# A change to a kernel

A Trainium2 kernel in raw Bass. Each change is traced through the code before it is run; then its result is given, and at the end why.

## The inputs

From the reference program:

~~~python
D_MODEL = 1024
BATCH = 1
SEQ = 256
DEPTH = 1
HEAD_DIM = 64
DIL_GROUPS = ((128, 1), (512, 4), (2048, 16))
A_HEADS_PER_GROUP = 4
A_HEADS = A_HEADS_PER_GROUP * len(DIL_GROUPS)
A_OUT = A_HEADS_PER_GROUP * HEAD_DIM
B_HEADS = 4
B_V_DIM = 2 * HEAD_DIM
B_OUT = B_HEADS * B_V_DIM
C_HEADS = 4
C_OUT = C_HEADS * HEAD_DIM
IDX_HEADS = 8
IDX_DIM = 64
TOPK_MAX = 256
D_FF = 2816
NUM_BUCKETS = 32
MAX_DISTANCE = 2048
BIAS_HEADS = A_HEADS + B_HEADS + C_HEADS
Q_BLOCK = 128
RMS_EPS = 1e-6
A_QKV_COLS = 3 * A_HEADS * HEAD_DIM
B_QK_COLS = 4 * B_HEADS * HEAD_DIM
B_V_COLS = B_HEADS * B_V_DIM
C_COLS = C_HEADS * HEAD_DIM + 2 * HEAD_DIM
IDX_COLS = IDX_HEADS * IDX_DIM + IDX_DIM + IDX_HEADS
GATE_COLS = 3 * D_MODEL
N_IN = A_QKV_COLS + B_QK_COLS + B_V_COLS + C_COLS + IDX_COLS + GATE_COLS
DEPTH_2 = 2
MEM_LEN = 256
MLA_HEADS = 8
MLA_NOPE = 64
MLA_ROPE = 32
MLA_V = 64
MLA_Q_RANK = 384
MLA_KV_RANK = 256
ROPE_BASE = 10000.0
NSA_HEADS = 8
NSA_KV_HEADS = 2
NSA_DH = 64
def setup_inputs(seed=0):
    out = dict(first_inputs(seed))
    for name, value in second_inputs(seed + 1).items():
        if name != "x":
            out[name + "_2"] = value
    return out
def setup_inputs(seed=0):
    import zlib
    import numpy as np
    out = dict(_drawn_inputs(seed))
    spreads = {}
    factors = {'diff_lambda': 6.145,
     'ffn2_norm': 3.001,
     'ln_in_g_2': 2.715,
     'ln_mem_g_2': 8.0,
     'ln_mem_b_2': 5.563,
     'mla_cq_g_2': 8.0,
     'mla_ckv_g_2': 8.0,
     'nsa_pe_k_2': 8.0,
     'nsa_w1_k_2': 3.304,
     'nsa_b1_k_2': 8.0,
     'nsa_w2_k_2': 3.446,
     'nsa_pe_v_2': 8.0,
     'nsa_b1_v_2': 8.0,
     'ffn_conv_b_2': 6.474}
    for name, (base, spread) in spreads.items():
        noise = np.random.default_rng([zlib.crc32(name.encode()), seed]).standard_normal(out[name].shape)
        drawn = base * np.exp(spread * noise) if base else spread * noise
        out[name] = __import__('jax').numpy.asarray(drawn.astype(out[name].dtype))
    for name, factor in factors.items():
        out[name] = (out[name] * factor).astype(out[name].dtype)
    return out
~~~

## The kernel

This version passes the check below. Parts that the changes do not touch are left out, as marked.

~~~python
import math
from contextlib import ExitStack
import numpy as np
import concourse.bass as bass
from concourse import mybir
F32 = mybir.dt.float32
ALU = mybir.AluOpType
ACT = mybir.ActivationFunctionType
AX = mybir.AxisListType
P = 128
T = 256
TT = T // P
# ... lines 13 to 15 left out
KF = DFF // P
HD = 64
# ... lines 18 to 22 left out
BIAS_HEADS = 20
# ... lines 24 to 37 left out
NC = 15
MQ = 96
W_GATES, W_QTA, W_TB, W_L, W_PTS, W_O1, W_GB = 9616, 15760, 18832, 23952, 25488, 27024, 29072
W_DUP, W_SEL, W_END = 30096, 30608, 31120
V_QM, V_KV, V_KF, V_CQT, V_CKVT, V_QTM, V_KTM, V_QTN, V_KTN = (
    3952, 5488, 7536, 9072, 9840, 10352, 12400, 14448, 16496)
V_ALIBI, V_MEMT, V_PTC, V_CWT = 18544, 20592, 22640, 23664
V_CW, V_CG = 22640, 22896
V_XQT, V_XKT, V_XV, V_HT = 0, 2048, 4096, 6144
RING = 4
SLOT = 4096
DOWN1, DOWN2 = (4, 4, 4, 4, 4, 2), (3, 3, 3, 3, 3, 3, 4)
FIRST_PANELS = [2] * 11 + [1] * 6 + [1] * 16 + [1] * 3 + [1] * 2 + [2] * 11 + [1] * 7
LAYER_PANELS = [1] * 4 + [1] * 2 + [1] * 2 + [1] * 2 + [1] * 4 + [1] * 2 + [1] * 2 + [2] * 11 + [1] * 7
N_FIRST, N_LAYER = len(FIRST_PANELS), len(LAYER_PANELS)
assert N_FIRST % RING == 0 and N_LAYER % RING == 0
(P_UP1, P_DN1, P_WIN, P_BRA, P_OUT1, P_UP2, P_DN2) = (0, 11, 17, 33, 36, 38, 49)
(L_WIN, L_UQ, L_UKV, L_CMP, L_OUT, L_WK, L_WV, L_WQ, L_WO, L_UP, L_DN) = (
    N_FIRST + x for x in (0, 4, 5, 6, 8, 10, 12, 14, 16, 18, 29))
(G_UP1, G_WIN, G_BRA, G_UP2) = (0, 11, 27, 33)
G_LAYER = 26
(H_WIN, H_UQ, H_UKV, H_CMP, H_WK, H_WV, H_WQ, H_UP) = (44 + x for x in (0, 4, 6, 8, 9, 11, 13, 15))
(B_N1, B_FLIP, B_N2, B_IDX, B_A, B_B, B_C, B_O, B_Y, B_N3, B_MEM) = (0, 4, 14, 18, 21, 27, 31, 33, 37, 41, 45)
B_LAYER = 42
(E_X, E_CW, E_NSA, E_CQ, E_MLA, E_O, E_X1, E_OX, E_X2) = (49 + x for x in (0, 4, 6, 14, 18, 26, 30, 34, 38))
# ... lines 63 to 70 left out
def constants():
    p = np.arange(P)
    ident = np.eye(P, dtype=np.float32)
    flip = ident[::-1].copy()
# ... lines 75 to 82 left out
    j = np.arange(T)
# ... lines 84 to 104 left out
def at(value, per, l):
    return value if l is None else value + per * l
# ... lines 107 to 125 left out
def two_blocks_kernel(nc, a, out):
    ctx = ExitStack()
    with ctx:
        def sb(name, shape):
            return ctx.enter_context(nc.sbuf_tensor(name, shape, F32))
        def sem(name):
            return ctx.enter_context(nc.semaphore(name))
        X = sb("x_res", [P, TT, D])
        XT = sb("x_t", [P, KD, T])
        ring = sb("ring", [P, RING, SLOT])
        W = sb("work", [P, W_END])
        shared = sb("shared", [P, 800])
        idf = sb("ident_flip", [P, 2 * P])
        small = sb("small", [P, 200])
        stat = sb("stat", [P, 232])
        ident, flip = idf[:, 0:P], idf[:, P:2 * P]
        VR, RS = stat[:, 0:48], stat[:, 48:96]
        MX, NM, SM, RC = (stat[:, 96 + 32 * j:128 + 32 * j].rearrange("p (b s) -> p b s", b=4) for j in range(4))
        PS = ctx.enter_context(nc.psum_tensor("scores_psum", [P, 2048], F32))
        PT = ctx.enter_context(nc.psum_tensor("turned_psum", [P, 1024], F32))
        PO = ctx.enter_context(nc.psum_tensor("out_psum", [P, 1024], F32))
        bias_rows = nc.dram_tensor("bias_rows", [BIAS_HEADS, 384], F32, kind="Internal").ap()
        def w(o, *shape):
            n = int(np.prod(shape))
            v = W[:, o:o + n]
            if len(shape) == 2:
                v = v.rearrange("p (a b) -> p a b", a=shape[0])
            if len(shape) == 3:
                v = v.rearrange("p (a b c) -> p a b c", a=shape[0], b=shape[1])
            if len(shape) == 4:
                v = v.rearrange("p (a b c d) -> p a b c d", a=shape[0], b=shape[1], c=shape[2])
            return v
        P1 = w(0, TT, N_ATT)
        gates = w(W_GATES, TT, 3 * D)
        QTA = w(W_QTA, 12, T)
        TB = w(W_TB, BIAS_HEADS, T)
        raw_bias = w(5632, BIAS_HEADS, T)
# ... lines 163 to 165 left out
        QTI = w(W_O1, 5, T)
        EB = w(W_L, 2, 512)
        SCR = w(W_L, 3072)
        GB = w(W_GB, 2, D)
        dup = w(W_DUP, TT, 2, P)
        SEL = w(W_SEL, TT, T)
        score = w(W_GB, T)
        top8 = w(W_GB + T, 8)
        bvec = w(W_DUP, 384)
        HT1 = w(0, KF, T)
# ... lines 176 to 179 left out
        def qtb(c):
            return P1[:, 0, c * T:(c + 1) * T] if c < 6 else P1[:, 1, (c - 6) * T:(c - 5) * T]
        def qtc(c):
            return P1[:, 1, 512 + c * T:512 + (c + 1) * T]
        onehot, bmask, relb = SCR[0:BUCKETS, 0:384], SCR[0:BIAS_HEADS, 384:768], SCR[0:BUCKETS, 768:788]
        P2 = w(0, TT, N_LIN)
        QM, KV, KFU = w(V_QM, TT, 768), w(V_KV, TT, D), w(V_KF, TT, 768)
        CQT, CKVT = w(V_CQT, 3, T), w(V_CKVT, 2, T)
        QTM, KTM, QTN, KTN = w(V_QTM, 8, T), w(V_KTM, 8, T), w(V_QTN, 8, T), w(V_KTN, 8, T)
        ALIBI, MEMT = w(V_ALIBI, 8, T), w(V_MEMT, KD, T)
        PTC = w(V_PTC, 1024)
        CW = w(V_CW, 2, P)
        CG = w(V_CG, 640)
        CWT = w(V_CWT, 4, 44)
# ... lines 194 to 207 stand in the diff
        vc = NHB[0:NC, 192:320].rearrange("p (g n) -> p g n", g=2)
        zero_bias = NHB[:, 384:640]
        rt = w(W_L, 4, 256)
        ngate = NHB[:, 640:688].rearrange("p (i h) -> p i h", i=TT)
        w_loaded = [sem(f"w_loaded{s}") for s in range(RING)]
        panel_done = sem("panel_done")
        half_done = sem("half_done")
        group_free = sem("group_free")
        gate_exp = sem("gate_exp")
        conv_done = sem("conv_done")
        turned = sem("turned")
        turned_out = sem("turned_out")
        rows_ready = sem("rows_ready")
        heads_ready = sem("heads_ready")
        var_ready = sem("var_ready")
        rstd_ready = sem("rstd_ready")
        sig_in = sem("sig_in")
        sig_exp = sem("sig_exp")
        raw_ready = sem("raw_ready")
        relu_ready = sem("relu_ready")
        index_used = sem("index_used")
        scores_ready = sem("scores_ready")
        logits_ready = sem("logits_ready")
        probs_ready = sem("probs_ready")
        mixed_ready = sem("mixed_ready")
        probs_turned = sem("probs_turned")
# ... lines 234 to 239 stand in the diff
        comp_used = sem("comp_used")
        waits_alone = sem("waits_alone")
        bias_mm = sem("bias_mm")
        bias_vec = sem("bias_vec")
        c_in, x_in, g_in, d_out, h_in, s_in = (sem(x) for x in (
            "consts_in", "x_in", "gain_in", "bias_stored", "bias_in", "first_gains_in"))
        t_in, m_in, p_in, done = (sem(x) for x in ("tables_in", "mem_in", "params_in", "stored"))
# ... lines 247 to 256 left out
        def _(sp):
# ... lines 258 to 262 left out
            def free(n, l=None, more=0):
                if n >= RING or l is not None:
                    sp.wait_ge(panel_done, at(n - RING + 1, N_LAYER, l) + more)
            def load(n, parts, l=None, more=0):
                free(n, l, more)
                for dst, src in parts:
                    sp.dma_start(dst, src).then_inc(w_loaded[n % RING], 16)
            def slot(n, k, cols, at_col=0, width=None):
                v = ring[:, n % RING, 0:k * cols].rearrange("p (k c) -> p k c", k=k)
                return v[:, :, at_col:at_col + (width or cols)]
            def rows(src, k0, k):
# ... lines 274 to 288 left out
            def cols(name):
                v = a[name][0].rearrange("(k p) c -> p k c", p=P)
                return lambda c: v[:, :, bass.ds(c, 256)]
            def down(n0, name, split):
                k0 = 0
                for j, k in enumerate(split):
                    load(n0 + j, [(slot(n0 + j, k, D), rows(a[name][0], k0, k))])
                    k0 += k
            up(P_UP1, cols("ffn1_w_gate"), cols("ffn1_w_up"), 0)
            down(P_DN1, "ffn1_w_down", DOWN1)
            win = a["w_in"][0].rearrange("(k p) c -> p k c", p=P)
            with sp.Fori(0, 2) as i:
                for j in range(4):
                    n = P_WIN + j
                    load(n, [(slot(n, KD, 512), win[:, :, bass.ds(2048 * i + 512 * j, 512)])], None, 4 * i)
            load(P_WIN + 8, [(slot(P_WIN + 8, KD, 512), win[:, :, 4096:4608])])
            load(P_WIN + 9, [(slot(P_WIN + 9, KD, 512, 0, 200), win[:, :, 4608:4808])])
            for j in range(6):
                n = P_WIN + 10 + j
                load(n, [(slot(n, KD, 512), win[:, :, C_GATE + 512 * j:C_GATE + 512 * j + 512])])
            for j, (name, k) in enumerate((("w_branch_a", 2), ("w_branch_b", 4), ("w_branch_c", 2))):
                load(P_BRA + j, [(slot(P_BRA + j, k, D), rows(a[name][0], 0, k))])
            for j in range(2):
                load(P_OUT1 + j, [(slot(P_OUT1 + j, 4, D), rows(a["w_out"][0], 4 * j, 4))])
            up(P_UP2, cols("ffn2_w_gate"), cols("ffn2_w_up"), 0)
            down(P_DN2, "ffn2_w_down", DOWN2)
            def lay(name, l, k0, k, per):
                return a[name].rearrange("l (k p) c -> p (l k) c", p=P)[:, bass.ds(per * l + k0, k), :]
            with sp.Fori(0, LAYERS) as l:
                for j in range(4):
                    n, width = L_WIN + j, min(512, N_LIN - 512 * j)
                    load(n, [(slot(n, KD, 512, 0, width), lay("w_in_2", l, 0, KD, KD)[:, :, 512 * j:512 * j + width])], l)
                load(L_UQ, [(slot(L_UQ, 3, 768), lay("mla_w_uq_2", l, 0, 3, 3))], l)
# ... lines 322 to 329 stand in the diff
                    n = L_WK + j
                    load(n, [(slot(n, KD, 512), lay("xa_wkv_2", l, 0, KD, KD)[:, :, 512 * j:512 * j + 512])], l)
                for j in range(2):
                    n = L_WQ + j
                    load(n, [(slot(n, KD, 512), lay("xa_wq_2", l, 0, KD, KD)[:, :, 512 * j:512 * j + 512])], l)
                for j in range(2):
                    load(L_WO + j, [(slot(L_WO + j, 4, D), lay("xa_wo_2", l, 4 * j, 4, 8))], l)
                def lcols(c0):
                    v = a["ffn_w_up_2"].rearrange("l (k p) c -> p (l k) c", p=P)
                    return lambda c: v[:, bass.ds(KD * l, KD), bass.ds(c + c0, 256)]
                up(L_UP, lcols(DFF), lcols(0), 0, l)
                k0 = 0
                for j, k in enumerate(DOWN2):
                    load(L_DN + j, [(slot(L_DN + j, k, D), lay("ffn_w_down_2", l, k0, k, KF))], l)
# ... lines 344 to 348 left out
        def _(pool):
            def every(src):
                return bass.AP(src.tensor, src.offset, [[0, P], [1, src.shape[0]]])
            pool.dma_start(GB[:, 0, :], every(a["ffn1_norm"][0])).then_inc(g_in, 16)
            pool.dma_start(shared[:, 0:384], bass.AP(a["qk_gain"].tensor, 0, [[0, P], [1, 384]])).then_inc(s_in, 16)
            pool.dma_start(shared[:, 384:640], bass.AP(a["diff_lambda"].tensor, 0, [[0, P], [1, 256]])).then_inc(s_in, 16)
            pool.dma_start(bo_gain, bass.AP(a["diff_out_norm"].tensor, 0, [[0, P], [1, P]])).then_inc(s_in, 16)
# ... lines 356 to 358 left out
            pool.dma_start(raw_bias, bass.AP(bias_rows.tensor, 0, [[1, P], [384, BIAS_HEADS], [1, T]])).then_inc(h_in, 16)
# ... lines 360 to 373 left out
            with pool.Fori(0, LAYERS) as l:
                def row(name, n, k=0):
                    return bass.AP(a[name].tensor, 0, [[0, P], [1, n * LAYERS]])[:, bass.ds(l * n, n)]
                pool.wait_ge(rows_ready, at(14, PER_Y, l))
                alone(pool, l)
                for k, (g, b) in enumerate((("ln1_g_2", "ln1_b_2"), ("ln2_g_2", "ln2_b_2"), ("ln3_g_2", "ln3_b_2"))):
# ... lines 380 to 388 left out
                    for t in range(3):
                        pool.dma_start(W[44 * (t % 2):44 * (t % 2) + 44, V_CW + P * (t // 2):V_CW + P * (t // 2) + P],
                                       cw[bass.ds(3 * l + t, 1), :, :].rearrange("o c p -> (o c) p")).then_inc(p_in, 16)
                    pool.dma_start(W[44:88, V_CW + P:V_CW + 2 * P],
                                   cb[bass.ds(l, 1), :, :].rearrange("o c p -> (o c) p")).then_inc(p_in, 16)
                    pool.dma_start(CG[:, 0:384], row("mla_cq_g_2", 384)).then_inc(p_in, 16)
                    pool.dma_start(CG[:, 384:640], row("mla_ckv_g_2", 256)).then_inc(p_in, 16)
                    for j, s in enumerate("kv"):
                        pool.dma_start(small[:, 64 * j:64 * j + 64],
                                       a[f"nsa_w2_{s}_2"].rearrange("l p c -> (l p) c")[bass.ds(P * l, P), :]).then_inc(p_in, 16)
# ... lines 399 to 406 stand in the diff
            mm = nc.tensor.matmul
            def arrived(n, l=None, more=0):
                s, v = loaded(n)
# ... lines 410 to 414 left out
            def weight_stationary(n, g, acts, l=None, more_w=0, more_g=0):
                arrived(n, l, more_w)
                o = group(g, l, more_g)
                for c in range(4):
                    for k in range(KD):
                        last = mm(o[:, c * T:(c + 1) * T], ring[:, n % RING, k * 512 + c * P:k * 512 + (c + 1) * P],
                                  acts[:, k, :], start=(k == 0), stop=(k == KD - 1))
                last.then_inc(panel_done, 1)
            def rows_stationary(n, gs, acts, kk, pitch, width, l=None, more_w=0, more_g=0):
                arrived(n, l, more_w)
                for j, g in enumerate(gs):
                    o = group(g, l, more_g)
                    for i in range(TT):
                        for k in range(kk):
                            c = k * pitch + j * width
                            last = mm(o[:, i * 512:i * 512 + width], acts[:, k, i * P:(i + 1) * P],
                                      ring[:, n % RING, c:c + width], start=(k == 0), stop=(k == kk - 1))
                last.then_inc(panel_done, 1)
            def residual_product(n0, split, acts, l=None, needs=None):
                k0, kk = 0, sum(split)
                for j, k in enumerate(split):
                    arrived(n0 + j, l)
                    final = j == len(split) - 1
                    steps = [(i, c) for i in range(TT) for c in range(k0, k0 + k)] if final else \
                        [(i, c) for c in range(k0, k0 + k) for i in range(TT)]
                    for i, c in steps:
                        if needs and i == 0:
                            needs(c)
                        for h in range(2):
                            o = (c - k0) * D + h * 512
                            last = mm((PT, PO)[i][:, h * 512:(h + 1) * 512], acts[:, c, i * P:(i + 1) * P],
                                      ring[:, (n0 + j) % RING, o:o + 512], start=(c == 0), stop=(c == kk - 1))
# ... lines 447 to 450 left out
            def wide_product(n0, split, g0, acts, l=None, needs=None):
                halves = [group(g0, l), group(g0 + 1, l)]
                k0, kk = 0, sum(split)
                for j, k in enumerate(split):
                    arrived(n0 + j, l)
                    for c in range(k0, k0 + k):
                        if needs:
                            needs(c)
                        for h in range(2):
                            for i in range(TT):
                                o = (c - k0) * D + h * 512
                                last = mm(halves[h][:, i * 512:(i + 1) * 512], acts[:, c, i * P:(i + 1) * P],
                                          ring[:, (n0 + j) % RING, o:o + 512], start=(c == 0), stop=(c == kk - 1))
                    last.then_inc(panel_done, 1)
                    k0 += k
            def batch(b, blocks, l=None):
                if b >= 2:
                    pe.wait_ge(turned_out, at(b - 1, B_LAYER, l))
                    alone(pe, l)
                c = (b % 2) * 512
                for x in blocks:
                    rows_in, width = x.shape[0], x.shape[1]
                    last = nc.tensor.transpose(PT[0:width, c:c + rows_in], x, ident[0:rows_in, 0:rows_in])
                    c += P
                last.then_inc(turned, 1)
            def turn_rows(b0, src, ready=None, l=None):
                for i in range(TT):
                    if ready:
# ... lines 479 to 485 stand in the diff
                else:
                    alone(pe, l)
                    with pe.Fori(0, 2) as i:
                        for j in range(4):
# ... lines 490 to 495 stand in the diff
                residual_product(n_dn, split, ht, l, hidden_ready)
            def query(x, s, i):
                k, n = x["kind"], x["n"]
# ... lines 499 to 507 left out
                    r = slice(64 * s, 64 * s + 64)
                    return [(qtc(n)[r, q], qtc(2)[r, :])]
                if k == "K":
# ... lines 511 to 519 stand in the diff
                if k == "A":
                    c = C_AV + (4 * s + n) * HD
                    return P1[:, kb, c:c + HD]
                if k == "B":
# ... lines 524 to 528 left out
                if k in "SW":
                    c = (D_VS if k == "S" else D_VW) + HD * ((2 * n + s) // 4)
# ... lines 531 to 534 left out
                return XV[:, kb, (2 * n + s) * T:(2 * n + s + 1) * T]
            def attend(units, u0, l=None):
                def scores(j):
# ... lines 538 to 540 left out
                    for s in range(x["subs"]):
                        o = (u % 2) * 1024 + s * x["pitch"]
                        pairs = query(x, s, x["tile"])
                        for c, (q, k) in enumerate(pairs):
                            last = mm(PS[:, o:o + x["keys"]], q, k[:, 0:x["keys"]], start=(c == 0), stop=(c == len(pairs) - 1))
                    last.then_inc(scores_ready, 1)
                def turn(j):
# ... lines 548 to 557 left out
                    for s in range(1 if x["kind"] == "B" else x["subs"]):
                        for kb in range(x["nk"]):
                            c = s * x["keys"] + kb * P
                            kw = min(P, x["keys"])
                            last = nc.tensor.transpose(PT[0:kw, o:o + P], Lbuf[:, u % 2, c:c + kw], ident)
                            o += P
                    last.then_inc(probs_turned, 1)
                def value(j):
# ... lines 566 to 571 left out
                    dv = P if k == "B" else T if k == "X" else HD
                    blocks = [(s, kb) for s in range(1 if k == "B" else x["subs"]) for kb in range(x["nk"])]
                    for n, (s, kb) in enumerate(blocks):
                        pt = PTC[0:NC, n * P:(n + 1) * P] if k == "K" else PTS[:, u % 2, n * P:(n + 1) * P]
# ... lines 576 to 578 left out
                        last = mm(PO[:, c:c + dv], pt, values(x, s, kb), start=first, stop=final)
# ... lines 580 to 585 left out
                        turn(j - 1)
                    if 0 <= j - 2:
                        value(j - 2)
            pe.wait_ge(c_in, 64)
# ... lines 590 to 602 stand in the diff
                for j in range(4):
                    rows_stationary(P_WIN + j, [G_WIN + j], XT, KD, 512, 512, None, 16 * i, 4 * i)
            rows_stationary(P_WIN + 8, [G_WIN + 8], XT, KD, 512, 512)
            rows_stationary(P_WIN + 9, [G_WIN + 9], XT, KD, 512, 200)
# ... lines 607 to 611 left out
            def index_scores(u):
                pe.wait_ge(turned_out, B_IDX + 3)
# ... lines 614 to 616 left out
                for s in range(2):
                    r = slice(64 * s, 64 * s + 64)
                    o = s * 512
                    last = mm(PO[:, o:o + T], QTI[r, n, i * P:(i + 1) * P], QTI[r, 4, :], start=True, stop=True)
# ... lines 621 to 639 left out
            pe.wait_ge(turned_out, B_C + 2)
# ... lines 641 to 644 left out
            pe.wait_ge(turned_out, B_O + 4)
# ... lines 646 to 648 left out
            pe.wait_ge(turned_out, B_Y + 4)
            residual_product(P_OUT1, [4, 4], XT)
            turn_rows(B_N3, O1, 9)
            pe.wait_ge(turned_out, B_N3 + 4)
            network(P_UP2, G_UP2, P_DN2, DOWN2, HT1)
            pe.wait_ge(rows_ready, 14)
            turn_rows(B_MEM, mem_in)
            with pe.Fori(0, LAYERS) as l:
                turn_rows(E_X, X, 13, l)
                pe.wait_ge(turned_out, at(E_X + 4, B_LAYER, l))
                for j in range(4):
                    rows_stationary(L_WIN + j, [H_WIN + j], XT, KD, 512, min(512, N_LIN - 512 * j), l)
                pe.wait_ge(p_in, at(PARAMS, PARAMS, l))
# ... lines 662 to 664 left out
                for j in range(4):
                    batch(E_NSA + j, [P2[:, i, D_NQ + (2 * j + s) * HD:D_NQ + (2 * j + s + 1) * HD] for s in range(2) for i in range(TT)], l)
                for j, c in enumerate((D_KC, D_VC, D_KS, D_KW)):
                    batch(E_NSA + 4 + j, [P2[:, i, c + s * HD:c + (s + 1) * HD] for s in range(2) for i in range(TT)], l)
# ... lines 669 to 672 left out
                pe.wait_ge(turned_out, at(E_CQ + 4, B_LAYER, l))
                rows_stationary(L_UQ, [H_UQ, H_UQ + 1], CQT, 3, 768, 384, l)
                rows_stationary(L_UKV, [H_UKV, H_UKV + 1], CKVT, 2, D, 512, l)
                pe.wait_ge(comp_in, at(1, 1, l))
                o = group(H_CMP, l)
# ... lines 678 to 686 stand in the diff
                    src = QM if j < 4 else KFU
                    batch(E_MLA + j, [src[:, i, (2 * (j % 4) + s) * MQ:(2 * (j % 4) + s + 1) * MQ] for s in range(2) for i in range(TT)], l)
                pe.wait_ge(comp_hid, at(1, 1, l))
                mm(PO[0:HD, 0:30], w2k, hidden[:, 0:30], start=True, stop=True)
                for g in range(2):
                    last = mm(PO[0:NC, 512 + g * HD:512 + (g + 1) * HD], hidden[:, 30 + g * NC:30 + (g + 1) * NC], w2v,
                              start=True, stop=True)
                last.then_inc(comp_out, 1)
                pe.wait_ge(turned_out, at(E_MLA + 8, B_LAYER, l))
# ... lines 696 to 698 left out
                pe.wait_ge(turned_out, at(E_O + 4, B_LAYER, l))
# ... lines 700 to 705 left out
                pe.wait_ge(turned_out, at(E_X1 + 4, B_LAYER, l))
# ... lines 707 to 711 left out
                pe.wait_ge(turned_out, at(E_OX + 4, B_LAYER, l))
                residual_product(L_WO, [4, 4], XT, l)
                turn_rows(E_X2, X, 25, l)
                pe.wait_ge(turned_out, at(E_X2 + 4, B_LAYER, l))
                network(L_UP, H_UP, L_DN, DOWN2, HT2, l)
        @block.scalar
        def _(act):
# ... lines 719 to 727 left out
            def batch_out(b, dst, parts=P, l=None, cols=None, scale=1.0):
                act.wait_ge(turned, at(b + 1, B_LAYER, l))
                n = cols or int(np.prod(dst.shape[1:]))
                src = PT[0:parts, (b % 2) * 512:(b % 2) * 512 + n]
                if len(dst.shape) == 3:
                    src = src.rearrange("p (a b) -> p a b", a=dst.shape[1])
                activation(dst, src, ACT.Copy, scale=scale).then_inc(turned_out, 1)
# ... lines 735 to 738 left out
            def gate_exps(n0, g0, l=None):
                def one(n, g, more):
                    act.wait_ge(panel_done, at(n + 1, N_LAYER, l) + more)
                    if g >= 2:
                        act.wait_ge(group_free, at(g - 1, G_LAYER, l) + more)
                    activation(EB[:, g % 2, :], psum_pair(g)[:, 0:512], ACT.Exp, scale=-1.0).then_inc(gate_exp, 1)
                if n0 == 0:
                    for j in range(8):
                        one(j, j, 0)
                else:
                    with act.Fori(0, 2) as i:
                        for j in range(4):
                            one(n0 + j, g0 + j, 4 * i)
                for j in range(8, 11):
                    one(n0 + j, g0 + j, 0)
            def attend(units, u0, l=None):
# ... lines 755 to 768 left out
                def out_of_psum(j):
# ... lines 770 to 775 left out
                    if x["kind"] == "K":
                        copy(PTC[0:NC, :], PT[0:NC, :]).then_inc(probs_out, 1)
                    else:
                        o = 0 if x["wide"] else (u % 2) * 512
                        copy(PTS[:, u % 2, 0:n], PT[:, o:o + n]).then_inc(probs_out, 1)
# ... lines 781 to 786 left out
            def evacuate(n, g, dst, width, l=None, more=0):
                act.wait_ge(panel_done, at(n + 1, N_LAYER, l) + more)
                o = psum_pair(g)
                for i in range(TT):
                    last = copy(dst(i), o[:, i * 512:i * 512 + width])
# ... lines 792 to 800 stand in the diff
                for j in range(4):
                    evacuate(P_WIN + j, G_WIN + j, lambda t: P1[:, t, bass.ds(2048 * i + 512 * j, 512)], 512, None, 4 * i)
            evacuate(P_WIN + 8, G_WIN + 8, lambda t: P1[:, t, 4096:4608], 512)
            evacuate(P_WIN + 9, G_WIN + 9, lambda t: P1[:, t, 4608:4808], 200)
# ... lines 805 to 811 left out
            def index_relu(u):
# ... lines 813 to 815 left out
                activation(EB[:, u % 2, :].rearrange("p (s n) -> p s n", s=2),
                           PO[:, :].rearrange("p (s n) -> p s n", s=2)[:, :, 0:T], ACT.Relu,
# ... lines 818 to 833 left out
            for c in range(4):
                dst = P1[:, 0, 512 * c:512 * c + 512] if c < 3 else P1[:, 1, 0:512]
                batch_out(B_B + c, dst)
# ... lines 837 to 848 left out
            gate_exps(P_UP2, G_UP2)
# ... lines 850 to 852 left out
            with act.Fori(0, LAYERS) as l:
# ... lines 854 to 857 left out
                    if j == 2:
                        rstd(14, 4, l)
                for j in range(2):
                    batch_out(E_CW + j, CWT[:, 2 * j:2 * j + 2, :].rearrange("p a b -> p (a b)"), P, l)
# ... lines 862 to 867 stand in the diff
                for j in range(2):
                    evacuate(L_UQ, H_UQ + j, lambda t: QM[:, t, 384 * j:384 * j + 384], 384, l)
                for j in range(2):
                    evacuate(L_UKV, H_UKV + j, lambda t: KV[:, t, 512 * j:512 * j + 512], 512, l)
# ... lines 872 to 874 left out
                for j in range(8):
                    dst = QTM if j < 4 else KTM
                    batch_out(E_MLA + j, dst[0:MQ, 2 * (j % 4):2 * (j % 4) + 2, :], MQ, l)
                act.wait_ge(comp_out, at(1, 1, l))
                copy(kcT, PO[0:HD, 0:30].rearrange("p (g n) -> p g n", g=2))
                copy(vc, PO[0:NC, 512:640].rearrange("p (g n) -> p g n", g=2)).then_inc(comp_used, 1)
                attend(UNITS_2, U1, l)
                turned_rows(E_O, XT, l)
                def projected(n, g, scale, dst):
                    act.wait_ge(panel_done, at(n + 1, N_LAYER, l))
                    activation(dst, psum_pair(g).rearrange("p (a b) -> p a b", a=4), ACT.Copy, scale=scale).then_inc(group_free, 1)
# ... lines 886 to 891 left out
                for j in range(2):
                    projected(L_WQ + j, H_WQ + j, T ** -0.5, XQT[:, 4 * j:4 * j + 4, :])
# ... lines 894 to 907 left out
        def _(dve):
            v = nc.vector
            dr = dve.drain
            def rstd(k, n, eps, scale, l=None):
                dr()
                v.tensor_scalar(VR[:, 0:n], VR[:, 0:n], scale, eps, ALU.mult, ALU.add).then_inc(var_ready, 1)
# ... lines 914 to 924 left out
            def layer_norm(k, rows, gains, wait_gains, l=None, residual_tile=None):
                bn = SCR[:, 2048:2048 + 12].rearrange("p (h s) -> p h s", h=2)
                ag = SCR[:, 2080:2082]
                for i in range(TT):
# ... lines 929 to 940 left out
                    v.scalar_tensor_tensor(rows[:, i, :], rows[:, i, :], RS[:, 0:1], gains[:, 1, :], ALU.mult,
                                           ALU.add).then_inc(rows_ready, 1)
# ... lines 943 to 972 left out
            def network(g0, e0, ht):
                def one(g, e, chunk, more):
                    dve.wait_ge(gate_exp, e + 1 + more)
                    o = psum_pair(g)
                    silu_product(g, o[:, 0:512], o[:, 512:1024], ht, chunk)
                if g0 == 0:
                    for j in range(8):
                        one(j, j, 2 * j, 0)
                else:
                    with dve.Fori(0, 2) as i:
                        for j in range(4):
                            one(g0 + j, e0 + j, bass.ds(8 * i + 2 * j, 2), 4 * i)
                for j in range(8, 11):
                    one(g0 + j, e0 + j, 2 * j, 0)
# ... lines 987 to 1000 left out
            def attend(units, u0, l=None):
                def logits(j):
# ... lines 1003 to 1015 left out
                    elif x["kind"] == "K":
# ... lines 1017 to 1022 left out
                        v.tensor_tensor(L3, L3, MX[:, b4, :, None].to_broadcast([P, 8, NC]), ALU.subtract).then_inc(logits_ready, 1)
                        return
                    else:
                        m = 2
                        for s in range(2):
                            src = PS[:, o + s * x["pitch"]:o + s * x["pitch"] + n]
                            dst = Lbuf[:, b, s * n:(s + 1) * n]
                            if x["kind"] == "C":
                                v.tensor_tensor(dst, src, SEL[:, x["tile"], 0:n], ALU.add)
                                dr()
                                src = dst
# ... lines 1034 to 1059 left out
                def output(j):
# ... lines 1061 to 1070 left out
                    if k == "K":
                        v.tensor_tensor(RC[:, b4, :], RC[:, b4, :], ngate[:, i, 0::3], ALU.mult)
                        dr()
                        v.tensor_tensor(O1[:, i, 512:1024].rearrange("p (h e) -> p h e", h=8), o.rearrange("p (h e) -> p h e", h=8),
                                        RC[:, b4, :, None].to_broadcast([P, 8, HD]), ALU.mult).then_inc(unit_done, 1)
# ... lines 1076 to 1081 left out
                    for s in range(m):
                        c = {"A": n * HD, "C": 768 + (2 * n + s) * HD, "M": (2 * n + s) * HD, "X": (2 * n + s) * T}.get(
                            k, 512 + (2 * n + s) * HD)
                        dst = O1[:, i, c:c + dv]
# ... lines 1086 to 1100 left out
            v.tensor_tensor(bvec[0:BIAS_HEADS, :], PO[0:BIAS_HEADS, 0:384], bmask, ALU.add).then_inc(bias_vec, 1)
# ... lines 1102 to 1180 left out
            v.tensor_scalar(lam[:, 4:5], lam[:, 4:5], LAM_INIT, None, ALU.add)
# ... lines 1182 to 1187 left out
            v.tensor_reduce(VR[:, 0:8], SCR[:, 0:1024].rearrange("p (a b) -> p a b", b=P), AX.X, ALU.add)
# ... lines 1189 to 1194 left out
            for j in range(3):
                dve.wait_ge(panel_done, P_BRA + j + 1)
                for h in range(2):
                    o = psum_pair(G_BRA + 2 * j + h)
                    for i in range(TT):
                        y = O1[:, i, 512 * h:512 * h + 512]
                        dst = y if j == 0 else SCR[:, 512 * i:512 * i + 512]
                        last = v.tensor_tensor(dst, o[:, i * 512:(i + 1) * 512], gates[:, i, j * D + 512 * h:j * D + 512 * h + 512], ALU.mult)
                    last.then_inc(group_free, 1)
                    dr()
                    for i in range(TT if j else 0):
                        y = O1[:, i, 512 * h:512 * h + 512]
                        last = v.tensor_tensor(y, y, SCR[:, 512 * i:512 * i + 512], ALU.add)
                    dr()
            both_tiles()
            rms_rows(8, 2, residual(P_OUT1 + 1, 2, 1.0, 1.0))
            network(G_UP2, 11, HT1)
            dve.wait_ge(m_in, 48)
# ... lines 1213 to 1219 stand in the diff
                    for i in range(TT):
                        v.tensor_tensor_reduce(out=SCR[:, 384 * (2 * j + i):384 * (2 * j + i) + n], in0=P2[:, i, c:c + n],
                                               in1=P2[:, i, c:c + n], scale=1.0 / n, scalar=0.0, op0=ALU.mult, op1=ALU.add,
                                               accum_out=VR[:, 2 * j + i:2 * j + i + 1])
                rstd(14, 4, RMS_EPS, 1.0, l)
                for j, (c, n) in enumerate(((D_CQ, 384), (D_CKV, 256))):
                    for i in range(TT):
                        x = P2[:, i, c:c + n]
# ... lines 1228 to 1238 stand in the diff
                    c = rope[:, i, 0, None, :].to_broadcast([P, heads, 16])
                    s = rope[:, i, 1, None, :].to_broadcast([P, heads, 16])
                    t = [rt[:, j, 0:16 * heads].rearrange("p (h n) -> p h n", h=heads) for j in range(4)]
                    for dst, x, y in zip(t, (x1, x2, x1, x2), (c, s, s, c)):
                        v.tensor_tensor(dst, x, y, ALU.mult)
                    dr()
                    v.tensor_tensor(d1, t[0], t[1], ALU.subtract)
                    v.tensor_tensor(d2, t[2], t[3], ALU.add)
                    dr()
                for i in range(TT):
                    q = QM[:, i, :].rearrange("p (h e) -> p h e", e=MQ)
                    kf = KFU[:, i, :].rearrange("p (h e) -> p h e", e=MQ)
# ... lines 1251 to 1253 left out
                    v.tensor_copy(kf[:, 1:8, 64:96], kf[:, 0:1, 64:96].to_broadcast([P, 7, 32]))
                    v.tensor_copy(kf[:, :, 0:HD], KV[:, i, :].rearrange("p (h e) -> p h e", e=P)[:, :, 0:HD])
                    v.tensor_scalar(QM[:, i, :], QM[:, i, :], MQ ** -0.5, None, ALU.mult)
# ... lines 1257 to 1260 left out
                for j in range(2):
                    v.tensor_scalar(hidden[:, 30 * j:30 * j + 30], o[:, j * 512:j * 512 + 30], b1[:, j:j + 1], None, ALU.add)
# ... lines 1263 to 1265 left out
                v.tensor_scalar(cube, cube, 0.044715, 1.0, ALU.mult, ALU.add)
# ... lines 1267 to 1287 left out
                def conv(n, g, chunk, more=0):
                    dve.wait_ge(panel_done, at(n + 1, N_LAYER, l) + more)
                    o = psum_pair(g)
                    for half, first in ((0, 22), (1, 0)):
                        for c in range(2):
                            src = o[:, (2 * half + c) * T:(2 * half + c + 1) * T]
                            dst = SCR[:, 1024 + (2 * half + c) * T:1024 + (2 * half + c + 1) * T]
# ... lines 1295 to 1338 left out
~~~

## The check

Each version is built for the chip and then run in the instruction-level simulator with its race detector on. The run must end, and the outputs must be finite and agree with the reference within bounds. A version can fail by a data race, a semaphore race, a deadlock, NaN or inf, wrong values, a read of memory that it has not written, or a refusal by the build. The simulator fills memory that was never written with NaN and refuses most reads of bytes that still belong to an earlier tile. The race detector takes semaphore waits and drains, with what follows from them, as order. Queue order serves between TensorE's matmuls and transposes, except in the row-tile case below; on another engine it does not order a compute instruction's write after an earlier compute instruction's read, whatever the distance. It also counts as data races, when nothing orders them, two engines on one PSUM bank and 32-partition quadrant, reads included; two matmuls from different row tiles of one tiling mode into one bank and quadrant; and two Pool instructions in which different Q7 cores both read or both write the same 16 partitions, the cores being counted from each operand's start partition. A wait on an engine's compute instruction covers its earlier compute instructions. Most reads of SBUF or PSUM bytes last written under another tensor's name are refused, padding included.

## Change 1, to the kernel above

~~~diff
--- before.py
+++ after.py
@@ -194,14 +194,14 @@
         XQT, XKT, XV, HT2 = w(V_XQT, KD, T), w(V_XKT, KD, T), w(V_XV, TT, D), w(V_HT, KF, T)
         mem_in = w(W_GATES, TT, D)
         mem_gain = w(W_QTA, 2, D)
-        stage_c = w(V_QTM, 2, 2, 32, NC)
+        stage_c = w(V_PTC, 2, 2, 16, NC)
         causal = shared[:, 0:256]
         cmp_bias = shared[:, 256:496].rearrange("p (i h n) -> p i h n", i=TT, h=8)
         cmp_ok = shared[:, 496:736].rearrange("p (i h n) -> p i h n", i=TT, h=8)
         rope = shared[:, 736:800].rearrange("p (i c n) -> p i c n", i=TT, c=2)
         w2k, w2v = small[:, 0:64], small[:, 64:128]
         b1 = small[:, 128:130]
-        pe_t = small[0:HD, 130:194].rearrange("p (a b) -> p a b", a=2)
+        pe_t = small[:, 130:162].rearrange("p (a b) -> p a b", a=2)
         NHB = w(V_CQT, 768)
         hidden, hexp = NHB[:, 0:60], NHB[:, 64:124]
         kcT = NHB[0:HD, 128:158].rearrange("p (g n) -> p g n", g=2)
@@ -234,6 +234,7 @@
         probs_out = sem("probs_out")
         values_ready = sem("values_ready")
         unit_done = sem("unit_done")
+        shift_in = sem("shift_in")
         comp_in = sem("comp_in")
         comp_hid = sem("comp_hid")
         comp_out = sem("comp_out")
@@ -322,8 +323,7 @@
                 load(L_UKV, [(slot(L_UKV, 2, D), lay("mla_w_ukv_2", l, 0, 2, 2))], l)
                 for j, name in enumerate(("nsa_w1_k_2", "nsa_w1_v_2")):
                     n = L_CMP + j
-                    src = a[name].rearrange("l (j e) c -> e (l j) c", e=HD)[:, bass.ds(32 * l, 32), :]
-                    load(n, [(ring[0:HD, n % RING, :].rearrange("p (j c) -> p j c", j=32), src)], l)
+                    load(n, [(slot(n, 16, P), lay(name, l, 0, 16, 16))], l)
                 for j in range(2):
                     load(L_OUT + j, [(slot(L_OUT + j, 4, D), lay("w_out_2", l, 4 * j, 4, 8))], l)
                 for j in range(4):
@@ -399,8 +399,8 @@
                         pool.dma_start(b1[:, j:j + 1],
                                        a[f"nsa_b1_{s}_2"].rearrange("l (p o) -> (l p) o", o=1)[bass.ds(P * l, P), :]).then_inc(p_in, 16)
                         with nc.allow_non_contiguous_dma("32 position rows of 64, turned"):
-                            pool.dma_start(pe_t[:, j, :],
-                                           a[f"nsa_pe_{s}_2"].rearrange("l j e -> e (l j)")[:, bass.ds(32 * l, 32)]).then_inc(p_in, 16)
+                            pool.dma_start(pe_t[:, j, :], a[f"nsa_pe_{s}_2"].rearrange(
+                                "l (t o) e -> (o e) (l t)", o=2)[:, bass.ds(16 * l, 16)]).then_inc(p_in, 16)
         PARAMS = 16 * 12
         @block.tensor
         def _(pe):
@@ -479,7 +479,7 @@
                         pe.wait_ge(rows_ready, at(ready + i, PER_Y, l))
                     for h in range(2):
                         batch(b0 + 2 * i + h, [src[:, i, c * P:(c + 1) * P] for c in range(4 * h, 4 * h + 4)], l)
-            def network(n_up, g_up, n_dn, split, ht, l=None):
+            def network(n_up, g_up, n_dn, split, ht, l=None, between=None):
                 if n_up == 0:
                     for j in range(8):
                         weight_stationary(j, g_up + j, XT)
@@ -490,6 +490,8 @@
                             weight_stationary(n_up + j, g_up + j, XT, l, 32 * i, 4 * i)
                 for j in range(8, 11):
                     weight_stationary(n_up + j, g_up + j, XT, l)
+                if between:
+                    between()
                 def hidden_ready(c):
                     if c % 2 == 0:
                         pe.wait_ge(group_free, at(g_up + c // 2 + 1, G_LAYER, l))
@@ -511,9 +513,9 @@
                     return [(QTN[0:HD, s, q], kcT[:, s // 4, :])]
                 if k in "SW":
                     h = 2 * n + s
-                    return [(QTN[0:HD, h, q], KTN[0:HD, (4 if k == "S" else 6) + h // 4, :])]
+                    return [(QTN[:, h, q], KTN[:, (4 if k == "S" else 6) + h // 4, :])]
                 if k == "M":
-                    return [(QTM[0:MQ, 2 * n + s, q], KTM[0:MQ, 2 * n + s, :])]
+                    return [(QTM[:, 2 * n + s, q], KTM[:, 2 * n + s, :])]
                 return [(XQT[:, 4 * n + 2 * s + c, q], XKT[:, 4 * n + 2 * s + c, :]) for c in range(2)]
             def values(x, s, kb):
                 k, n = x["kind"], x["n"]
@@ -590,13 +592,15 @@
             mm(PO[0:BIAS_HEADS, 0:384], relb, onehot, start=True, stop=True).then_inc(bias_mm, 1)
             turn_rows(B_N1, O1, 1)
             pe.wait_ge(turned_out, B_N1 + 4)
-            pe.wait_ge(h_in, 16)
-            for c in range(10):
-                b = B_FLIP + c
-                pe.wait_ge(turned_out, b - 1)
-                mm(PT[:, (b % 2) * 512:(b % 2) * 512 + 512], flip, raw_bias[:, 2 * c:2 * c + 2, :], start=True,
-                   stop=True).then_inc(turned, 1)
-            network(P_UP1, G_UP1, P_DN1, DOWN1, HT1)
+            def bias_tables():
+                pe.wait_ge(h_in, 16)
+                for c in range(10):
+                    b = B_FLIP + c
+                    pe.wait_ge(turned_out, b - 1)
+                    mm(PT[:, (b % 2) * 512:(b % 2) * 512 + 512], flip, raw_bias[:, 2 * c:2 * c + 2, :], start=True,
+                       stop=True).then_inc(turned, 1)
+                pe.wait_ge(turned_out, B_FLIP + 10)
+            network(P_UP1, G_UP1, P_DN1, DOWN1, HT1, None, bias_tables)
             turn_rows(B_N2, O1, 3)
             pe.wait_ge(turned_out, B_N2 + 4)
             with pe.Fori(0, 2) as i:
@@ -678,9 +682,9 @@
                 for j in range(2):
                     n = L_CMP + j
                     arrived(n, l)
-                    for t in range(32):
-                        last = mm(o[:, j * 512:j * 512 + 30], ring[0:HD, n % RING, t * P:(t + 1) * P],
-                                  stage_c[0:HD, j, :, t, :], start=(t == 0), stop=(t == 31))
+                    for t in range(16):
+                        last = mm(o[:, j * 512:j * 512 + 30], ring[:, n % RING, t * P:(t + 1) * P],
+                                  stage_c[:, j, :, t, :], start=(t == 0), stop=(t == 15))
                     last.then_inc(panel_done, 1)
                 pe.wait_ge(rows_ready, at(18, PER_Y, l))
                 for j in range(8):
@@ -792,9 +796,9 @@
                 last.then_inc(group_free, 1)
             rstd_tiles(0)
             turned_rows(B_N1, XT)
+            gate_exps(P_UP1, G_UP1)
             for c in range(10):
                 batch_out(B_FLIP + c, TB[:, 2 * c:2 * c + 2, :])
-            gate_exps(P_UP1, G_UP1)
             rstd_tiles(2)
             turned_rows(B_N2, XT)
             with act.Fori(0, 2) as i:
@@ -862,6 +866,8 @@
                 for j in range(8):
                     dst = QTN if j < 4 else KTN
                     batch_out(E_NSA + j, dst[0:HD, 2 * (j % 4):2 * (j % 4) + 2, :], HD, l, scale=HD ** -0.5 if j < 4 else 1.0)
+                act.wait_ge(turned_out, at(E_NSA + 6, B_LAYER, l))
+                act.dma_start(W[HD:P, V_KTN:V_KTN + 4 * T - 1], W[0:HD, V_KTN + 1:V_KTN + 4 * T]).then_inc(shift_in, 16)
                 for j in range(3):
                     batch_out(E_CQ + j, CQT[:, j, :], P, l)
                 batch_out(E_CQ + 3, CKVT, P, l)
@@ -1213,7 +1219,10 @@
             layer_norm(10, mem_in, mem_gain, lambda: None)
             layer_norm(12, X, GB, gains_in(3), None, residual(P_DN2 + 6, 3, 0.5, 1.0))
             dve.wait_ge(t_in, 32)
+            v.memset(W[HD:P, V_QTN:V_QTN + 8 * T], 0.0)
+            v.memset(W[HD:P, V_KTN + 4 * T:V_KTN + 8 * T], 0.0)
             with dve.Fori(0, LAYERS) as l:
+                v.memset(W[MQ:P, V_QTM:V_QTM + 16 * T], 0.0)
                 dve.wait_ge(group_free, at(H_WIN + 2, G_LAYER, l))
                 dve.wait_ge(p_in, at(PARAMS, PARAMS, l))
                 for j, (c, n) in enumerate(((D_CQ, 384), (D_CKV, 256))):
@@ -1228,11 +1237,12 @@
                         v.scalar_tensor_tensor(x, x, RS[:, 2 * j + i:2 * j + i + 1], CG[:, c:c + n], ALU.mult, ALU.mult)
                 both_tiles()
                 dve.wait_ge(turned_out, at(E_NSA + 8, B_LAYER, l))
+                dve.wait_ge(shift_in, at(16, 16, l))
                 for j in range(2):
                     for g in range(2):
-                        src = W[0:HD, V_KTN + (2 * j + g) * T:V_KTN + (2 * j + g + 1) * T]
-                        win = bass.AP(src.tensor, src.offset, [list(src.ap[0]), [1, 32], [16, NC]])
-                        last = v.tensor_tensor(stage_c[0:HD, j, g, :, :], win, pe_t[:, j, :, None].to_broadcast([HD, 32, NC]), ALU.add)
+                        src = W[:, V_KTN + (2 * j + g) * T:V_KTN + (2 * j + g + 1) * T]
+                        win = bass.AP(src.tensor, src.offset, [list(src.ap[0]), [2, 16], [16, NC]])
+                        last = v.tensor_tensor(stage_c[:, j, g, :, :], win, pe_t[:, j, :, None].to_broadcast([P, 16, NC]), ALU.add)
                 last.then_inc(comp_in, 1)
                 dve.wait_ge(group_free, at(H_CMP, G_LAYER, l))
                 def rotate(x1, x2, d1, d2, i, heads):
~~~

### Trace

1. Hunks in order.
 - Views: `stage_c` goes from V_QTM (10352) to V_PTC (22640) with shape 2,2,16,15. `pe_t` becomes `small[:, 130:162]`.
 - New semaphore `shift_in`.
 - SP: compression weights load as 16 chunks of 128 rows.
 - Pool: position rows load onto 128 partitions.
 - PE `network`: a `between` hook before the down product.
 - PE `query`: S, W and M operands take all 128 partitions of QTN, KTN, QTM and KTM.
 - PE: the ten flip matmuls move into the hook.
 - PE: the compression product runs 16 steps.
 - ACT: `gate_exps(P_UP1, G_UP1)` moves ahead of the ten flip copies.
 - ACT: a DMA shifts KTN heads 0 to 3 by one column into partitions 64 to 127.
 - DVE: two memsets before the layer loop, one at its head.
 - DVE: a `shift_in` wait and a 128-partition staging add.

2. Views. `stage_c` holds 2·2·16·15 = 960 floats, 22640 to 23600. It lies over CW (22640 to 22896) and CG (22896 to 23536) and ends before CWT (23664). PE reads CW for the E_CW transposes, whose `turned_out` count is passed by DVE's wait on E_NSA + 8. DVE reads CG in the `scalar_tensor_tensor` before `both_tiles()`; that helper's body is left out, so whether it drains is not shown. PTC is written only in attention, after `comp_hid` and the MLA batches.

3. Weights. Row r of the 2048 is j·64 + e. With r = 128k + p this gives p = 64o + e and j = 2k + o. The slot holds 16·128 = 2048 of 4096 columns. `pe_t` by "l (t o) e -> (o e) (l t)" puts position 2t + o, element e on the same partition; both merges are regular (o steps 64, e steps 1; t steps 128 and 16·128 = 2048 = the l step). The DMA count stays, so PARAMS holds.

4. Staging window. Partition e reads column 2t + 16n; partition 64 + e reads the shifted copy, so column 2t + 1 + 16n. First trip: 0 and 1. Last: t = 15, n = 14 gives 254 and 255. The last shifted column read over four heads is 3·256 + 254 = 1022. The DMA writes 4·256 − 1 = 1023 columns, 0 to 1022, so nothing unwritten is read there.

5. Shift DMA. `act.wait_ge(turned_out, at(E_NSA + 6, ...))` covers batches E_NSA + 4 and + 5, which fill KTN heads 0 to 3. DVE waits `at(16, 16, l)`, that is, a full 16 per layer. The source is partitions 0 to 63 and the destination 64 to 127, so the two do not overlap.

6. Flip hook. Does it deadlock? The up panels need groups freed by DVE, which needs `gate_exp`, which now no longer waits for flips. The first flip waits `turned_out` 3, the last 12. Then ACT's copies bring 14, which PE awaits before the down product overwrites PT. `raw_bias` begins at 5632, exactly where HT1 (22·256 = 5632) ends, so the hidden rows written before the flips leave it intact.

7. EB against the bias constants. EB at W_L (23952, 1024 floats) lies over `onehot` and `bmask` in SCR. PE reads `onehot` before the first panel, and ACT waits on `panel_done`. DVE's `bmask` read was formerly ordered by h_in and the flips. Now it is ordered if that add comes before the `rows_ready` increments that PE's B_N1 turns await; the neighbouring lines are left out, so this stays undecided.

8. Zero rows. QTN memset covers 14448 to 16496 on partitions 64 to 127; KTN heads 4 to 7 cover 17520 to 18544. ACT writes only `dst[0:HD]` there, and XQT, XKT, XV and HT2 end at 11776, so these zeros survive both layers. Starts 64 and 96 lie on quadrant bounds. HT2 (6144 to 11776) does overwrite part of QTM, which explains why that memset sits in the loop.

9. Who else uses 10352 to 14448 when `v.memset(W[MQ:P, V_QTM:V_QTM + 16 * T], 0.0)` first runs? `mem_in = w(W_GATES, TT, D)` covers 9616 to 11664. Tile 0 is 9616 to 10640, tile 1 is 10640 to 11664. The memset hits columns 736 to 1023 of tile 0 and all of tile 1, on partitions 96 to 127.

10. Is `mem_in` dead by then? PE runs `pe.wait_ge(rows_ready, 14)` and then `turn_rows(B_MEM, mem_in)`, reading all 128 partitions through transposes. `rows_ready` reaches 13 and 14 from `layer_norm(12, X, ...)`, as `turn_rows(E_X, X, 13, l)` confirms. DVE runs that norm and then `dve.wait_ge(t_in, 32)`, the two outer memsets, and the loop memset. So PE may begin reading only at 14, while DVE goes on past its own fourteenth increment.

11. Could a wait close that? `t_in` counts table DMAs, not PE's turns. The residual inside `layer_norm(12)` waits on the P_DN2 panel, which PE finishes before B_MEM. The first wait that follows B_MEM is `dve.wait_ge(group_free, at(H_WIN + 2, ...))`, and it stands after the memset. The Trainium skill states that engines run in parallel and that only semaphores order them. No printed line orders PE's read before DVE's write; the lines issuing the `t_in` DMAs are left out, but that count names the tables.

12. Second trip: DVE reaches the memset after layer 0's final residual, which needs PE's last down panel, hence after HT2 and QTM reads. Only the first trip is exposed.

13. Ranking. The unordered memset over `mem_in` stands on every schedule, as PE's read and DVE's write both follow `rows_ready` 14 with nothing between. Zeros in `mem_in` would also spoil memory values, but the race comes first. The `bmask` and CG questions are weaker and of the same kind. The forecast is a data race.

Verdict before the run: it fails with a data race (chance of passing: 6 in 100).

### Result

The version failed with a data race.

~~~text
RaceCondition: Single-core race (core 0)
READ(work) without proper synchronization with prior op WRITE(work) which is DVE instruction #450, but this READ is only synchronized with DVE instructions through #447.
Prior Instruction I-6015 : DVE Memset out=[dt.float32@work_set+2997872:[[31120, 32], [1, 4096]]] mode=Const constant=0 
Current Instruction I-2373 :  PE Matmult out=[dt.float32@turned_psum_set+128:[[1024, 128], [1, 128]]] in=[dt.float32@ident_flip_set:[[256, 128], [1, 128]], dt.float32@work_set+10256:[[31120, 128], [1, 128]]] start_tensor_calc=True stop_tensor_calc=True is_transpose=True tile_size=(128, 128) tile_position=(0, 0) 
~~~

## Trying a fix

Steps 9 to 11 found this fault. The memset is DVE instruction #450 in the message, at partition 96, column 10352; the transpose at `work_set+10256` reads `mem_in` columns 640 to 767, overlapping from 736. Its synchronization reaches only #447. The loop memset needs a wait that covers those turns.

~~~diff
--- before.py
+++ after.py
@@ -1223,6 +1223,6 @@
             v.memset(W[HD:P, V_KTN + 4 * T:V_KTN + 8 * T], 0.0)
             with dve.Fori(0, LAYERS) as l:
+                dve.wait_ge(group_free, at(H_WIN + 2, G_LAYER, l))
                 v.memset(W[MQ:P, V_QTM:V_QTM + 16 * T], 0.0)
-                dve.wait_ge(group_free, at(H_WIN + 2, G_LAYER, l))
                 dve.wait_ge(p_in, at(PARAMS, PARAMS, l))
                 for j, (c, n) in enumerate(((D_CQ, 384), (D_CKV, 256))):
~~~

The `group_free` wait follows ACT's evacuation of L_WIN groups, which PE fills after all B_MEM transposes, so the memset now comes after them. PE's `rows_ready` 18 wait still precedes the M scores and likely covers the memset. No count changes and no wait cycle is added. The left-out drain in `both_tiles()` for CG and the `bmask` order remain the risks of a hidden fault. Chance of passing: 85 in 100.

The patched version failed with a data race.

~~~text
RaceCondition: Single-core race (core 0)
WRITE(work) without proper synchronization with prior op READ(work) which is DVE instruction #461, but this WRITE is only synchronized with DVE instructions through #459.
Prior Instruction I-6038 : DVE TensorScalarPtr out=[dt.float32@work_set+1976:[[31120, 128], [1, 384]]] in=[dt.float32@work_set+1976:[[31120, 128], [1, 384]], dt.float32@stat_set+49:[[232, 128], [1, 1]], dt.float32@work_set+22896:[[31120, 128], [1, 384]]] op0=AluOpType.mult reverse0=False op1=AluOpType.mult reverse1=False apply_transpose=False is_tensor_scalar_addr=False is_scalar_tensor_tensor=True is_tensor_tensor_scan=False negate_second_output=False 
[cut]
~~~

### A second try, on top of the first

The race over `mem_in` is gone; one that it hid now shows. The prior instruction, DVE #461, is the `scalar_tensor_tensor` with j = 0, i = 1: it takes `RS` from `stat` column 49 and reads CG at 22896, 384 columns. The current instruction is cut. The likely writer is the staging add: with j = 0, g = 1 it fills columns 22880 to 23120 of the moved `stage_c`, over CG. The write is ordered only through #459, so nothing between drains DVE; the waits on `turned_out` and `shift_in` do not order its own #461. Step 2 left this open. Moving `stage_c` to V_PTC set it off. A drain before the adds must supply the order; it covers all four CG reads and all four adds and keeps the new place.

~~~diff
--- before.py
+++ after.py
@@ -1239,4 +1239,5 @@
                 dve.wait_ge(turned_out, at(E_NSA + 8, B_LAYER, l))
                 dve.wait_ge(shift_in, at(16, 16, l))
+                dr()
                 for j in range(2):
                     for g in range(2):
~~~

The drain finishes the CG reads, #461 included, before any staging add writes. It waits on DVE alone, so no cycle of waits arises and no count changes. CW's transposes are already covered by `turned_out`, and PTC's later writes by `comp_hid`. What remains is a further hidden fault, perhaps in the second trip over QTM or the shifted KTN rows; the printed waits appear to cover both. Chance of passing: 84 in 100.

The patched version passed the check.

The run confirms that the later memset and the `dr()` together pass; the patched version was not run on a chip. Both faults are cured, and the whole change stays. The memset now waits until the first two L_WIN groups are free. The second message cuts its current instruction, so the staging add as the writer is inferred from the columns and from the drain that ended the race. The body of `both_tiles()` is left out; the message shows only that the write was not ordered after #461.

## Why change 1 failed

The Trainium skill's overview page gives the first rule: engines run in parallel, and unsynchronised access to the same memory is a real hazard. Before the change no DVE write stood between `rows_ready` 14 and the `group_free` wait, so the memory rows stayed whole until PE had turned them. A chip could turn zeros instead (not run).

The second rule is the check's: outside TensorE, queue order does not order a compute instruction's write after an earlier compute instruction's read. Before the change `stage_c` lay at V_QTM, apart from CG, so the adds needed no drain after the CG reads.

The trace in hindsight. The forecast was right. Steps 9 to 11 decided the first fault, and their columns 736 and 11664 hold, as do 960 and 1022 in steps 2 and 4.

Step 2 found the overlap of `stage_c` with CG and left the drain open. Step 13 then called that question weaker; the run after the first patch bears it out as a second fault, and the patched version passes with `dr()` before the adds. Step 7's `bmask` doubt rested on left-out lines; the patched version keeps that order and passes, which settles it for the checker only.

To carry over. When a clearing write is added at a loop head over a reused work buffer, list every earlier view of those bytes and find the wait on the writing engine that follows the last read by another engine, especially for the first trip. When a view is moved over bytes that its own engine still reads, look for a drain between that read and the new write, or a wait that covers the read.
